# A change to a kernel

A Trainium2 kernel in raw Bass. Each change is traced through the code before it is run; then its result is given, and at the end why.

## The inputs

From the reference program:

~~~python
D_MODEL = 1024
BATCH = 1
SEQ = 256
DEPTH = 2
CHUNK = 64
WINDOW = 128
WIN_CHUNKS = WINDOW // CHUNK
WIN_KEYS = WIN_CHUNKS * CHUNK
ATTN_WIDTH = D_MODEL // 2
POOL_WIDTH = D_MODEL - ATTN_WIDTH
HEAD_DIM = 64
N_Q_HEADS = ATTN_WIDTH // HEAD_DIM
N_KV_HEADS = 2
Q_PER_KV = N_Q_HEADS // N_KV_HEADS
KV_WIDTH = N_KV_HEADS * HEAD_DIM
POOL_WINDOWS = (2, 4, 8, 16)
N_POOL_GROUPS = len(POOL_WINDOWS)
POOL_GROUP_WIDTH = POOL_WIDTH // N_POOL_GROUPS
IN_WIDTH = ATTN_WIDTH + 2 * KV_WIDTH + POOL_WIDTH
D_FF = 2816
N_EXPERTS = 8
TOP_K = 2
N_DENSE = (DEPTH + 1) // 2
N_MOE = DEPTH // 2
RMS_EPS = 1e-6
kernel_name = "hybrid_swa_sink_pool_moe_sandwich"
_drawn_inputs = setup_inputs
def setup_inputs(seed: int = 0) -> dict:
    key = jax.random.key(seed)
    ks = jax.random.split(key, 20)
    f = jnp.float32
    def nrm(k, shape, fan_in):
        return jax.random.normal(k, shape, f) * (fan_in ** -0.5)
    def gain(k, shape):
        return 1.0 + 0.1 * jax.random.normal(k, shape, f)
    return {
        "x": jax.random.normal(ks[0], (BATCH, SEQ, D_MODEL), f),
        "pre_mix_gain": gain(ks[1], (DEPTH, D_MODEL)),
        "w_in": nrm(ks[2], (DEPTH, D_MODEL, IN_WIDTH), D_MODEL),
        "attn_sinks": jax.random.normal(ks[3], (DEPTH, N_Q_HEADS), f),
        "pool_w": nrm(ks[4], (DEPTH, N_POOL_GROUPS, POOL_GROUP_WIDTH, POOL_GROUP_WIDTH), POOL_GROUP_WIDTH),
        "pool_scale": gain(ks[5], (DEPTH, POOL_WIDTH)),
        "attn_out_gain": gain(ks[6], (DEPTH, ATTN_WIDTH)),
        "pool_out_gain": gain(ks[7], (DEPTH, POOL_WIDTH)),
        "w_out": nrm(ks[8], (DEPTH, D_MODEL, D_MODEL), D_MODEL),
        "post_mix_gain": gain(ks[9], (DEPTH, D_MODEL)),
        "pre_ffn_gain": gain(ks[10], (DEPTH, D_MODEL)),
        "post_ffn_gain": gain(ks[11], (DEPTH, D_MODEL)),
        "dense_w_gate": nrm(ks[12], (N_DENSE, D_MODEL, D_FF), D_MODEL),
        "dense_w_up": nrm(ks[13], (N_DENSE, D_MODEL, D_FF), D_MODEL),
        "dense_w_down": nrm(ks[14], (N_DENSE, D_FF, D_MODEL), D_FF),
        "moe_router": nrm(ks[15], (N_MOE, D_MODEL, N_EXPERTS), D_MODEL),
        "moe_w_gate": nrm(ks[16], (N_MOE, N_EXPERTS, D_MODEL, D_FF), D_MODEL),
        "moe_w_up": nrm(ks[17], (N_MOE, N_EXPERTS, D_MODEL, D_FF), D_MODEL),
        "moe_w_down": nrm(ks[18], (N_MOE, N_EXPERTS, D_FF, D_MODEL), D_FF),
    }
def setup_inputs(seed=0):
    import zlib
    import numpy as np
    out = dict(_drawn_inputs(seed))
    spreads = {}
    factors = {}
    for name, (base, spread) in spreads.items():
        noise = np.random.default_rng([zlib.crc32(name.encode()), seed]).standard_normal(out[name].shape)
        drawn = base * np.exp(spread * noise) if base else spread * noise
        out[name] = __import__('jax').numpy.asarray(drawn.astype(out[name].dtype))
    for name, factor in factors.items():
        out[name] = (out[name] * factor).astype(out[name].dtype)
    return out
~~~

## The kernel

This version passes the check below. Parts that the changes do not touch are left out, as marked.

~~~python
from contextlib import ExitStack
import concourse.bass as bass
from concourse import mybir
F32 = mybir.dt.float32
F32R = mybir.dt.float32r
I32 = mybir.dt.int32
ACT = mybir.ActivationFunctionType
ALU = mybir.AluOpType
AX = mybir.AxisListType
P = 128
EPS = 1e-6
CHUNK = 64
HEAD_DIM = 64
N_HEADS = 8
POOL_WINDOWS = (2, 4, 8, 16)
PAD = 16
FAR = 2.0 ** 100
NOT_CHOSEN = -4096.0
PRE_MIX, POOL, ATTN, POST_MIX, PRE_FFN, POST_FFN = range(6)
T_MIX, T_OUT, T_FFN = range(3)
B_GU, B_TP, B_MISC, B_Y = 0, 2, 3, 4
# ... lines 22 to 28 stand in the diff
def build_trunk(nc, x, pre_mix_gain, w_in, attn_sinks, pool_w, pool_scale, attn_out_gain, pool_out_gain, w_out,
                post_mix_gain, pre_ffn_gain, post_ffn_gain, dense_w_gate, dense_w_up, dense_w_down, moe_router,
                moe_w_gate, moe_w_up, moe_w_down, out):
    _, S, D = x.shape
    DEPTH = w_in.shape[0]
    E, _, F = moe_w_gate.shape[1:]
    KT = D // P
    TT = S // P
    FC = 256
    NCH = F // FC
    HALF = D // 2
    NG = len(POOL_WINDOWS)
# ... lines 41 to 63 left out
    PIECES = 2 * NCH
    WIDE = 2 * FC
# ... lines 66 to 93 left out
    with ExitStack() as ctx:
        def sb(name, shape, dt=F32, at=ctx):
            return at.enter_context(nc.sbuf_tensor(name, shape, dt))
        def sem(name):
            return ctx.enter_context(nc.semaphore(name))
        lead = sb("lead", [P, 96])
        raw_gu = sb("raw_gu", [P, 2, KT, 2 * FC])
        raw_d = sb("raw_d", [P, 2, 2, D])
        hi_gu = sb("hi_gu", [P, 2, KT, 2 * FC], F32R)
        lo_gu = sb("lo_gu", [P, 2, KT, 2 * FC], F32R)
# ... lines 104 to 118 left out
        ident = sb("ident", [P, P])
        ident_r = sb("ident_r", [P, P], F32R)
# ... lines 121 to 125 left out
        recip_count = sb("recip_count", [P, NG, PAD])
# ... lines 127 to 135 left out
        bias = sb("bias", [P, TT, N_HEADS, P], F32R, at=mix)
        means0 = sb("means0", [P, NG, P], at=mix)
        means1 = sb("means1", [P, NG, P], at=mix)
# ... lines 139 to 142 left out
        u_rows = sb("u_rows", [P, TT, HALF], at=mix)
        pooled_t = sb("pooled_t", [P, TT, NG, P], at=mix)
# ... lines 145 to 151 left out
        means_prev = sb("means_prev", [P, NG, PAD], at=mix)
        v_rows = sb("v_rows", [P, TT, 2, AW], at=mix)
        v_mid = sb("v_mid", [P, 2, AW], at=mix)
        row_max = sb("row_max", [P, TT, N_HEADS], at=mix)
        top = sb("top", [P, TT, N_HEADS], at=mix)
        neg_top = sb("neg_top", [P, TT, N_HEADS], at=mix)
        sink_gap = sb("sink_gap", [P, TT, N_HEADS], at=mix)
        sink_exp = sb("sink_exp", [P, TT, N_HEADS], at=mix)
        denom_all = sb("denom_all", [P, TT, N_HEADS], at=mix)
        inv_denom = sb("inv_denom", [P, TT, N_HEADS], at=mix)
# ... lines 162 to 167 stand in the diff
            return ps[:, B_SCORES[t] + s // 4, (s % 4) * P:(s % 4 + 1) * P]
        def in_order(keys, t):
# ... lines 170 to 173 left out
        silu = sb("silu", [P, 2, FC])
# ... lines 175 to 202 left out
        before = sb("before", [P, P], F32R)
# ... lines 204 to 214 left out
        slot = sb("slot", [P, 2, TT, E + 1])
# ... lines 216 to 238 left out
        ps = ctx.enter_context(nc.psum_tensor("ps", [P, 8, 512], F32))
# ... lines 240 to 257 left out
        gu_loaded = [[sem(f"gu_loaded{b}_{h}") for h in range(2)] for b in range(2)]
# ... lines 259 to 263 left out
        gu_hi_done = sem("gu_hi_done")
        gu_lo_done = sem("gu_lo_done")
        gu_used = sem("gu_used")
        d_hi_done = sem("d_hi_done")
        d_lo_done = sem("d_lo_done")
        d_used = sem("d_used")
# ... lines 270 to 275 stand in the diff
        root_done = sem("root_done")
        rstd_done = sem("rstd_done")
# ... lines 278 to 285 left out
        u_mm = sem("u_mm")
        q_mm = sem("q_mm")
        k_turned = sem("k_turned")
        kv_copied = sem("kv_copied")
# ... lines 290 to 292 left out
        pooled_mm = sem("pooled_mm")
        pooled_copied = sem("pooled_copied")
# ... lines 295 to 365 left out
        scattered = sem("scattered")
# ... lines 367 to 374 stand in the diff
            gain_plan += [(2, l, POST_FFN)] if l == 0 else [(1, l, PRE_FFN), (0, l, POST_FFN)]
        def gain_of(l, n):
            at = next(i for i, g in enumerate(gain_plan) if g[1:] == (l, n))
# ... lines 378 to 380 left out
        def gain_level(s, fill):
# ... lines 382 to 392 left out
        def piece(parity, h, columns=None):
            if columns is None:
                return (slice(None), parity, slice(h * KT // 2, (h + 1) * KT // 2))
            return (slice(None), parity, slice(None), slice(columns, columns + FC))
# ... lines 397 to 402 stand in the diff
            if m < M_U1A:
                return slot, h, (slice(None), slot, slice(None), slice(h * FC, (h + 1) * FC))
            if m < M_OUT0A:
                return slot, h, (slice(None), slot, slice(h * KT // 2, (h + 1) * KT // 2), slice(0, FC))
            return slot, h, (slice(None), slot, slice(h * KT // 2, (h + 1) * KT // 2))
        def mix_count(l, m):
            return 2 * use_mix(l, 0) + m + 1
        block = ctx.enter_context(nc.Block())
        @block.sync
        def _(sp):
            def free_piece(use, h):
                if not (isinstance(use, int) and use < 2):
                    sp.wait_ge(gu_lo_done, use * 2 + (h - 3))
            W_IN_COLUMNS = {M_KV: HALF, M_U0: HALF + 2 * P, M_Q0: 0, M_Q1: FC, M_U1A: HALF + 4 * P, M_U1B: HALF + 4 * P}
            def load_mix(l, m):
                slot, h, _ = mix_piece(l, m)
                base = 2 * use_mix(l, 0)
# ... lines 420 to 429 left out
                if free > 0:
                    sp.wait_ge(gu_lo_done, free)
                k0, kn = (0, KT) if m < M_U1A else (h * KT // 2, KT // 2)
                if m < M_U1A:
                    to, c0, n = slice(h * FC, (h + 1) * FC), W_IN_COLUMNS[m], FC
                elif m < M_OUT0A:
                    to, c0, n = slice(0, FC), W_IN_COLUMNS[m], FC
                else:
                    to, c0, n = slice(0, WIDE), (m - M_OUT0A) // 2 * WIDE, WIDE
# ... lines 439 to 558 left out
        def _(pool):
            def load_gain(n):
                s, l, what = gain_plan[n]
                fill = gain_of(l, what)[1]
                if fill:
                    _, lf, former = [g for g in gain_plan[:n] if g[0] == s][-1]
# ... lines 565 to 575 left out
                    g = {POST_MIX: post_mix_gain, PRE_FFN: pre_ffn_gain, POST_FFN: post_ffn_gain}[what]
                    pool.dma_start(gains[s][:], wide(g)).then_inc(gain_loaded[s], 16)
# ... lines 578 to 583 stand in the diff
                for s in range(N_HEADS):
# ... lines 585 to 593 stand in the diff
                pool.wait_ge(masks_made, MASKS_FILLED)
                for g, w in enumerate(POOL_WINDOWS):
                    pool.affine_select(out=band[:, g, :], in_=band[:, g, :], compare_op=ALU.is_gt, fill=0.0, base=w,
                                       pattern=[[-1, P]], channel_multiplier=1).then_inc(masks_made, 1)
                    pool.affine_select(out=means_prev[:, g, :], in_=means_prev[:, g, :], compare_op=ALU.is_gt, fill=0.0,
# ... lines 599 to 604 stand in the diff
                pool.tensor_copy(v_mid[0:CHUNK, :, 0:HEAD_DIM], v_rows[0:CHUNK, 1, :, 0:HEAD_DIM]).then_inc(v_mid_ready, 1)
                pool.wait_ge(v_mid_ready, 2 * l + 1)
                pool.tensor_copy(v_mid[CHUNK:P, :, 0:HEAD_DIM], v_rows[CHUNK:P, 0, :, 0:HEAD_DIM]).then_inc(v_mid_ready, 1)
            pool.memset(ident[:], 0.0).then_inc(const_made, 1)
            pool.memset(eps[:], EPS).then_inc(const_made, 1)
            pool.wait_ge(const_made, 2)
            pool.affine_select(out=ident[:], in_=ident[:], compare_op=ALU.not_equal, fill=1.0, base=0,
                               pattern=[[-1, P]], channel_multiplier=1).then_inc(const_made, 1)
# ... lines 613 to 618 stand in the diff
            pool.wait_ge(gu_hi_done, 3)
            for n in (0, 1):
# ... lines 621 to 635 left out
            pool.iota(slot_iota[:], pattern=[[1, P]], base=0, channel_multiplier=0,
                      allow_small_or_imprecise_dtypes=True).then_inc(ffn_const_made, 1)
# ... lines 638 to 640 left out
            pool.iota(tok_iota[:], pattern=[[P, TT], [0, 2]], base=0, channel_multiplier=1,
                      allow_small_or_imprecise_dtypes=True).then_inc(ffn_const_made, 1)
            pool.iota(dest0[:], pattern=[[0, TT], [P, E - 1]], base=1, channel_multiplier=0,
                      allow_small_or_imprecise_dtypes=True).then_inc(ffn_const_made, 1)
            pool.wait_ge(ffn_const_made, 6)
            pool.affine_select(out=before0[:], in_=before0[:], compare_op=ALU.is_gt, fill=0.0, base=0,
                               pattern=[[1, P]], channel_multiplier=-1).then_inc(ffn_const_made, 1)
            pool.affine_select(out=tie[:], in_=tie[:], compare_op=ALU.is_gt, fill=0.0, base=0,
                               pattern=[[1, E], [-1, E]], channel_multiplier=0).then_inc(ffn_const_made, 1)
# ... lines 650 to 678 left out
        def _(act):
# ... lines 680 to 699 left out
            def split_mix(l, m):
                slot, h, at = mix_piece(l, m)
                act.wait_ge(gu_loaded[slot][h], 32 * (use_mix(l, m // 2) // 2 + 1))
                if m in (M_Q0, M_Q1) and l:
                    act.wait_ge(d_used, NCH)
                elif m in (M_U1A, M_U1B):
                    act.wait_ge(kv_mm, TT * (l + 1))
                elif m in (M_OUT0A, M_OUT0B):
                    act.wait_ge(q_mm, 2 * (l + 1))
                elif m in (M_OUT1A, M_OUT1B):
                    act.wait_ge(u_mm, 2 * TT * (l + 1))
                act.copy(hi_gu[at], raw_gu[at]).then_inc(gu_hi_done, 1)
            def split_first(l, j):
# ... lines 713 to 719 left out
                act.copy(hi_gu[at], raw_gu[at]).then_inc(gu_hi_done, 1)
            def norm(idx, src, junk_out, n):
# ... lines 722 to 724 left out
                act.activation(root[:, at], sum_sq[:, at], ACT.Sqrt, scale=1.0 / n,
                               bias=eps[:, 0:1]).then_inc(root_done, 1)
            def norm_by_halves(l, n, t, b, junk_rows=junk_squares, ready=lambda h: None):
# ... lines 728 to 736 left out
                act.activation(sum_sq[:, at], second, ACT.Identity, scale=1.0 / D, bias=eps[:, 0:1]).then_inc(sq_done, 1)
                act.wait_ge(sq_done, idx + 1)
                act.activation(root[:, at], first, ACT.Sqrt, scale=1.0 / D, bias=sum_sq[:, at]).then_inc(root_done, 1)
# ... lines 740 to 756 left out
            def copy_kv(l, t):
                act.wait_ge(kv_mm, TT * l + t + 1)
                r = scale_of(norm_id(l, PRE_MIX, t))
                act.activation(k_rows[:, t, :, :, :], ps[:, B_KV[t], 0:P].rearrange("p (g a d) -> p g a d", g=2, a=1)
                               .broadcast_to([P, 2, 2, HEAD_DIM]), ACT.Copy, scale=r).then_inc(kv_copied, 1)
                act.activation(v_rows[:, t, :, 0:HEAD_DIM], ps[:, B_KV[t], P:2 * P].rearrange("p (g d) -> p g d", g=2),
# ... lines 763 to 774 stand in the diff
                for s in range(N_HEADS):
                    act.activation(probs[t][:, s, :], scores_at(t, s), ACT.Exp,
                                   bias=neg_top[:, t, s:s + 1], scale=HEAD_DIM ** -0.5).then_inc(exp_done, 1)
                act.wait_ge(gap_ready, TT * l + t + 1)
                act.activation(sink_exp[:, t, :], sink_gap[:, t, :], ACT.Exp).then_inc(sink_exp_done, 1)
# ... lines 780 to 783 left out
            def head_norm(l, n, t):
# ... lines 785 to 788 left out
                c0 = HALF if n == POOL else 0
# ... lines 790 to 811 left out
            def mixing(l):
# ... lines 813 to 842 left out
                act.copy(scale_rows[:], ps[:, B_SCALES, 0:S]).then_inc(scales_copied, 1)
                if l == 0:
                    act.copy(gain_cols[:, 2 * KT:3 * KT], ps[:, B_SCALES, S:S + KT]).then_inc(gain_cols_ready, 1)
                act.wait_ge(k_turned, l + 1)
                act.copy(k_t[:], ps[:, B_KT, :].rearrange("p (g s) -> p g s", g=2)).then_inc(k_copied, 1)
                split_mix(l, M_OUT0A)
# ... lines 849 to 864 stand in the diff
                split_mix(l, M_OUT1B)
# ... lines 866 to 882 left out
                act.copy(router[:, :, 0, :], router_raw[:]).then_inc(router_hi_done, 1)
# ... lines 884 to 899 left out
            def network():
                def split_d(c, m):
# ... lines 902 to 905 left out
                    for k in range(2):
                        act.copy(hi_d[:, k, :], raw_d[:, c % 2, k, :]).then_inc(d_hi_done, 1)
                def turn(chunk, to=ht_hi):
                    act.wait_ge(h_turned, chunk + 1)
                    act.copy(to[:], ps[:, B_TP, :].rearrange("p (k s) -> p k s", k=2)).then_inc(ht_hi_done, 1)
# ... lines 911 to 1100 left out
        def _(pe):
# ... lines 1102 to 1138 left out
            def spread_scales(l):
                if l == 0:
                    pe.wait_ge(ffn_rows_loaded, 16)
                    pe.transpose(ps[:, B_SCALES, S:S + KT], gain_rows[0:KT, 1, :], ident[0:KT, 0:KT])
                pe.wait_ge(rstd_done, norm_id(l, PRE_MIX, TT - 1) + 1)
                for t in range(TT):
# ... lines 1145 to 1153 stand in the diff
                return last
            def cols_times(slot, c0, o):
                for k in range(KT):
                    last = mm3(o, hi_gu[:, slot, k, c0:c0 + P], lo_gu[:, slot, k, c0:c0 + P], xt_hi[:, k, :],
                               xt_lo[:, k, :], k == 0, k == KT - 1)
                return last
            def weights_ready(l, m, k):
                if l == 0 and m in (M_KV, M_U0) and k < KT // 2:
                    pe.wait_ge(first_lo, m + 1)
                else:
                    pe.wait_ge(gu_lo_done, mix_count(l, m))
            def kv(l, t, between=None):
                def ready(k):
                    if between and k == KT // 2:
                        between()
                    raw_ready(l, T_MIX, t, k)
# ... lines 1170 to 1183 stand in the diff
                    last = cols_times(use_mix(l, 1) % 2, n * FC + m * P, ps[:, B_Q[n], m * S:(m + 1) * S])
                last.then_inc(q_mm, 1)
            def turn_keys(l):
                pe.wait_ge(kv_copied, 2 * TT * (l + 1))
                for g in range(2):
                    for t in range(TT):
                        last = pe.transpose(in_order(ps[:, B_KT, g * S:(g + 1) * S], t),
# ... lines 1191 to 1196 left out
            def score_products(l, t):
                for m in range(4):
                    for r in range(2):
# ... lines 1200 to 1205 left out
                        for c, own in enumerate((keys[:, CHUNK:3 * CHUNK], in_order(keys, 1))):
                            at = slice(c * CHUNK, (c + 1) * CHUNK)
                            last = pe.matmul(scores_at(t, 4 * r + m)[at], q_t[rows64, m, P + c * CHUNK:P + (c + 1) * CHUNK],
                                             own, start=False, stop=True, skip_group_check=True)
                last.then_inc(scores_mm, 1)
            def turn_probs(l, t):
                pe.wait_ge(exp_done, N_HEADS * (TT * l + t + 1))
                for s in range(N_HEADS):
                    last = pe.transpose(scores_at(t, s), probs[t][:, s, :], ident[:])
                last.then_inc(probs_turned, 1)
            def attend(l, t):
                pe.wait_ge(probs_copied_a, TT * l + t + 1)
                pe.wait_ge(probs_copied_v, TT * l + t + 1)
                if t:
# ... lines 1220 to 1231 stand in the diff
                for g in range(NG):
                    c = slice(g * P, (g + 1) * P)
                    o = ps[:, B_POOLED[t], c]
                    last = pe.matmul(o, u_rows[:, t, c], (means0, means1)[t][:, g, :], start=True, stop=t == 0)
                    if t:
                        last = pe.matmul(o[:, 0:PAD], u_rows[:, 0, c], means_prev[:, g, :], start=False, stop=True)
                last.then_inc(pooled_mm, 1)
            def pool_products(l, t):
                pe.wait_ge(pooled_copied, TT * l + t + 1)
                pe.wait_ge(pool_w_loaded, 16 * (l + 1))
                if t:
                    pe.wait_ge(pool_scaled, TT * l + 1)
                for g in range(NG):
                    last = pe.matmul(ps[:, B_POOL_OUT, g * P:(g + 1) * P], pooled_t[:, t, g, :], pool_w_sb[:, g, :],
                                     start=True, stop=True)
                last.then_inc(pool_mm, 1)
            def out_products(l, t, n, after):
                slot = use_mix(l, W_IN_USES + n) % 2
                a = slice(t * P, (t + 1) * P)
                for k in range(KT):
                    if t == 0 and k % (KT // 2) == 0:
                        pe.wait_ge(gu_lo_done, mix_count(l, M_OUT0A + 2 * n + k // (KT // 2)))
# ... lines 1254 to 1264 left out
            def mixing(l):
                if l == 0:
                    pe.wait_ge(zeros_warm, 1)
                    warm(4)
                    turn_raw(l, T_MIX, 0, turn_gains)
                    warm(4)
# ... lines 1271 to 1276 stand in the diff
                    kv(l, 1)
                q(l, 0)
                spread_scales(l)
                turn_keys(l)
# ... lines 1281 to 1287 stand in the diff
                score_biases(0)
# ... lines 1289 to 1305 stand in the diff
                out_products(l, 0, 1, {0: lambda: turn_rows(l, T_OUT, 1)})
# ... lines 1307 to 1341 left out
            def all_piece(j, t, between=None):
                hi, lo = flat_piece(hi_gu, piece_slot(0, j)), flat_piece(lo_gu, piece_slot(0, j))
                a = slice(t * P, (t + 1) * P)
                pe.wait_ge(gu_lo_done, piece_of(0, 0, j) + (PIECE0 + 1))
# ... lines 1346 to 1642 left out
            pe.wait_ge(const_made, 4)
# ... lines 1644 to 1654 left out
        def _(dve):
            steps = [0]
            def link(ins):
                steps[0] += 1
                ins.then_inc(vec_step, 1)
                dve.wait_ge(vec_step, steps[0])
            def split_gu(use, parity, h, columns=None):
                dve.wait_ge(gu_hi_done, use * 2 + (h + 1))
                at = piece(parity, h, columns)
                dve.tensor_tensor(lo_gu[at], raw_gu[at], hi_gu[at].bitcast(F32), ALU.subtract
                                  ).then_inc(gu_lo_done, 1)
            def split_mix(l, m):
                dve.wait_ge(gu_hi_done, mix_count(l, m))
# ... lines 1668 to 1673 stand in the diff
                if half == 0:
                    dve.wait_ge(first_hi, m + 1)
                else:
                    dve.wait_ge(gu_hi_done, mix_count(0, m))
                dve.tensor_tensor(lo_gu[at], raw_gu[at], hi_gu[at].bitcast(F32), ALU.subtract
                                  ).then_inc(first_lo if half == 0 else gu_lo_done, 1)
# ... lines 1680 to 1698 left out
            def scale_of(idx):
                at = norm_column(idx)
                dve.wait_ge(root_done, idx + 1)
                dve.reciprocal(rstd[:, at], root[:, at]).then_inc(rstd_done, 1)
# ... lines 1703 to 1710 left out
            def pre_norm(l, n, t):
                s, fill = gain_of(l, n)
                r = scale_of(norm_id(l, n, t))
                dve.wait_ge(gain_loaded[s], gain_level(s, fill))
                dve.scalar_tensor_tensor(rows[:, t, :], x_res[:, t, :], r, gains[s][:], ALU.mult, ALU.mult
                                         ).then_inc(rows_ready, 1)
            def weighted_halves(l, n, t, b, to=rows):
                s, fill = gain_of(l, n)
                dve.wait_ge(gain_loaded[s], gain_level(s, fill))
                for h in range(2):
# ... lines 1721 to 1723 left out
                    dve.tensor_tensor(to[:, t, cols], ps[:, b + h, :], gains[s][:, cols], ALU.mult).then_inc(vec_step, 1)
# ... lines 1725 to 1735 left out
            def post_norm(l, n, t, src):
                s, fill = gain_of(l, n)
                r = scale_of(norm_id(l, n, t))
# ... lines 1739 to 1762 stand in the diff
                link(dve.tensor_reduce(row_max[:, t, :], banks(B_SCORES[t], 2).rearrange("p (s k) -> p s k", k=P), AX.X,
                                       ALU.max))
                sink = sinks[:, l, :].rearrange("p (m r) -> p r m", r=2)
                by = lambda x: x[:, t, :].rearrange("p (r m) -> p r m", r=2)
                link(dve.scalar_tensor_tensor(by(top), by(row_max), HEAD_DIM ** -0.5, sink, ALU.mult, ALU.max))
                dve.tensor_scalar(neg_top[:, t, :], top[:, t, :], -1.0, None, ALU.mult).then_inc(top_ready, 1)
                dve.tensor_tensor(by(sink_gap), sink, by(top), ALU.subtract).then_inc(gap_ready, 1)
# ... lines 1770 to 1773 left out
            def attention_out(l, t):
                dve.wait_ge(attn_mm, TT * l + t + 1)
                dve.wait_ge(sink_exp_done, TT * l + t + 1)
                mixed = ps[:, B_ATTN[t]:B_ATTN[t] + 2, 0:4 * AW].rearrange("p r (m c) -> p r m c", c=AW)
                by = lambda x: x[:, t, :].rearrange("p (r m) -> p r m", r=2)
                link(dve.tensor_tensor(by(denom_all), mixed[:, :, :, HEAD_DIM], by(sink_exp), ALU.add))
                link(dve.reciprocal(inv_denom[:, t, :], denom_all[:, t, :]))
                dve.tensor_tensor(rows[:, t, 0:HALF].rearrange("p (m r d) -> p m r d", r=2, d=HEAD_DIM),
# ... lines 1782 to 1787 stand in the diff
                dve.wait_ge(pool_mm, TT * l + t + 1)
                dve.tensor_tensor(rows[:, t, HALF:D], ps[:, B_POOL_OUT, :], gains[s][:, 0:HALF], ALU.mult
                                  ).then_inc(pool_scaled, 1)
            def head_norm(l, n, t):
                s, fill = gain_of(l, ATTN)
                dve.wait_ge(gain_loaded[s], gain_level(s, fill))
                c0 = HALF if n == POOL else 0
# ... lines 1795 to 1801 left out
            def mixing(l):
                if l == 0:
# ... lines 1804 to 1811 left out
                    split_mix(l, M_Q0)
# ... lines 1813 to 1819 stand in the diff
                    raw_low(l, T_MIX, 0, 1)
                    post_halves(0, POST_FFN, 1, B_Y + 2)
                    split_mix(l, M_Q0)
# ... lines 1823 to 1826 left out
                    split_mix(l, M_Q1)
                split_mix(l, M_U1A)
                split_mix(l, M_U1B)
                copy_q(l, 0)
# ... lines 1831 to 1847 stand in the diff
                split_mix(l, M_OUT1B)
# ... lines 1849 to 1876 left out
            def first_hidden(idx):
                _, t, place = FIRST_HIDDEN[idx]
                dve.wait_ge(silu_done, idx + 1)
                dve.scalar_tensor_tensor(hidden[:, place, :], ps[:, FIRST_BANKS[idx], FC:2 * FC], ffn_scale(t),
                                         silu[:, place, :], ALU.mult, ALU.mult).then_inc(h_done, 1)
            def ffn_scale(t):
                return rstd[:, norm_column(norm_id(0, PRE_FFN, t))]
            def network():
                def split_d(c, chunk, between=None):
                    for k in range(2):
# ... lines 1887 to 1892 left out
                        dve.tensor_tensor(lo, raw_d[:, c % 2, k, :], hi.bitcast(F32), ALU.subtract).then_inc(d_lo_done, 1)
# ... lines 1894 to 2070 left out
            def experts():
# ... lines 2072 to 2106 left out
                for n in range(2):
                    ks = slice(n * 4, (n + 1) * 4)
                    dve.wait_ge(last_hi_done, n + 1)
                    dve.scalar_tensor_tensor(half_of(xt_lo, 0)[:, ks, :], ps[:, B_Y + n, :].rearrange("p (k s) -> p k s", k=4),
                                             slot_gate[:, 0:1], half_of(xt_hi, 0)[:, ks, :].bitcast(F32), ALU.mult,
                                             ALU.subtract).then_inc(last_lo_done, 1)
# ... lines 2113 to 2118 left out
            def finish(t):
                s, fill = gain_of(1, POST_FFN)
                dve.tensor_tensor(rows[:, t, :], acc[:, t, :], gains[s][:], ALU.mult).then_inc(gained, 1)
# ... lines 2122 to 2124 left out
            def overflow_experts():
# ... lines 2126 to 2129 left out
                with dve.Fori(0, E // 2) as i:
                    for q in (E, E + 1):
# ... lines 2132 to 2137 left out
                        dve.tensor_tensor(half_of(xt_lo, q % 2), banks(B_HT, 2).rearrange("p (k s) -> p k s", k=KT),
                                          half_of(xt_hi, q % 2).bitcast(F32), ALU.subtract).then_inc(over_lo_done, 1)
# ... lines 2140 to 2148 left out
                        for t in range(TT):
                            dve.wait_ge(scattered, e * TT + (t + 1))
                            dve.scalar_tensor_tensor(acc[:, t, :], banks(B_HT, 2), gates[:, t, bass.ds(e, 1)],
                                                     acc[:, t, :], ALU.mult, ALU.add).then_inc(expert_added, 1)
                dve.wait_ge(expert_added, TT * E)
# ... lines 2154 to 2163 stand in the diff
                    network()
            count = experts()
# ... lines 2166 to 2189 left out
~~~

## The check

Each version is built for the chip and then run in the instruction-level simulator with its race detector on. The run must end, and the outputs must be finite and agree with the reference within bounds. A version can fail by a data race, a semaphore race, a deadlock, NaN or inf, wrong values, a read of memory that it has not written, or a refusal by the build. The simulator fills memory that was never written with NaN and refuses most reads of bytes that still belong to an earlier tile.

## Change 1, to the kernel above

~~~diff
--- before.py
+++ after.py
@@ -22,7 +22,7 @@
 B_HT, B_XG = 6, 7
 B_LOGITS, B_PLACES, B_COUNTS, B_ALL, B_XG0 = 4, 4, 7, ((0, 1), (5, 6)), (3, 7)
 B_XT = {T_MIX: (2, 4), T_OUT: (4, 6), T_FFN: (4, 6)}
-B_KV, B_U, B_Q, B_KT, B_POOLED, B_POOL_OUT = (0, 2), (1, 0), (3, 7), 6, (1, 0), 1
+B_KV, B_U, B_Q, B_KT, B_POOLED, B_POOL_OUT = (0, 2), (1, 3), (4, 7), 6, (1, 0), 1
 B_WARM, B_GAIN_COLS, B_SCALES = 0, 7, 5
 B_SCORES, B_ATTN, B_OUT = (4, 6), (4, 2), (0, 2)
 AW = HEAD_DIM + 1
@@ -162,6 +162,7 @@
         mix.close()
         probs = (probs0, probs1)
         far = u_rows[:, 0, 0:TT * P].rearrange("p (t s) -> p t s", t=TT)
+        opposite = pooled_t[:, 0].rearrange("p g s -> p (g s)")[:, 0:TT * P].rearrange("p (t s) -> p t s", t=TT)
         slope_row = u_rows[:, 0, TT * P:TT * P + N_HEADS]
         band = u_rows[:, 1, :].rearrange("p (g s) -> p g s", g=NG)
         def scores_at(t, s):
@@ -270,6 +271,7 @@
         const_made = sem("const_made")
         masks_made = sem("masks_made")
         attn_const_made = sem("attn_const_made")
+        counts_inverted = sem("counts_inverted")
         v_mid_ready = sem("v_mid_ready")
         ffn_const_made = sem("ffn_const_made")
         sq_done = sem("sq_done")
@@ -367,8 +369,9 @@
         expert_added = sem("expert_added")
         out_stored = sem("out_stored")
         FINAL = TT * (2 * DEPTH - 1)
-        MASKS_FILLED = 2 + NG + N_HEADS + 3
+        MASKS_FILLED = 7 + NG + N_HEADS + 2
         MASKS = MASKS_FILLED + 2 * NG
+        ATTN_CONSTS = 7 + NG
         gain_plan = []
         for l in range(DEPTH):
             gain_plan += [(1, l, ATTN), (2, l, POOL), (0, l, POST_MIX)]
@@ -397,6 +400,7 @@
         FIRST_BANKS = (B_GU, B_GU + 1, B_MISC, B_GU + 1)
         FIRST_HIDDEN = [(0, 0, 1), (1, 0, 0), (0, 1, 1), (1, 1, 1)]
         U_ORDER = [(0, 0), (1, 0), (0, 1), (1, 1)]
+        EARLY, LATE = range(KT // 2), range(KT // 2, KT)
         M_KV, M_U0, M_Q0, M_Q1, M_U1A, M_U1B, M_OUT0A, M_OUT0B, M_OUT1A, M_OUT1B = range(2 * MIX_USES)
         def mix_piece(l, m):
             slot, h = use_mix(l, m // 2) % 2, m % 2
@@ -578,6 +582,8 @@
             def make_masks():
                 pool.iota(far, pattern=[[0, TT], [-1, P]], base=0, channel_multiplier=1,
                           allow_small_or_imprecise_dtypes=True).then_inc(masks_made, 1)
+                pool.iota(opposite, pattern=[[0, TT], [1, P]], base=0, channel_multiplier=-1,
+                          allow_small_or_imprecise_dtypes=True).then_inc(masks_made, 1)
                 pool.memset(band[:], 1.0).then_inc(masks_made, 1)
                 for g, w in enumerate(POOL_WINDOWS):
                     pool.memset(means_prev[:, g, :], 1.0 / w).then_inc(masks_made, 1)
@@ -585,9 +591,16 @@
                     h = (s % 4) * 2 + s // 4
                     slope = 2.0 ** (-8.0 * (h + 1) / N_HEADS)
                     pool.memset(slope_row[:, s:s + 1], -slope * HEAD_DIM ** 0.5).then_inc(masks_made, 1)
-                pool.wait_ge(masks_made, 2 + NG + N_HEADS)
+                pool.wait_ge(masks_made, 3 + NG + N_HEADS)
+                pool.affine_select(out=far, in_=far, compare_op=ALU.is_gt, fill=0.0, base=0,
+                                   pattern=[[0, TT], [-1, P]], channel_multiplier=1).then_inc(masks_made, 1)
+                pool.affine_select(out=opposite, in_=opposite, compare_op=ALU.is_gt, fill=0.0, base=0,
+                                   pattern=[[0, TT], [1, P]], channel_multiplier=-1).then_inc(masks_made, 1)
                 pool.affine_select(out=band[:], in_=band[:], compare_op=ALU.is_gt, fill=0.0, base=1,
                                    pattern=[[0, NG], [1, P]], channel_multiplier=-1).then_inc(masks_made, 1)
+                pool.wait_ge(masks_made, 6 + NG + N_HEADS)
+                pool.tensor_tensor(far, far, opposite, ALU.add).then_inc(masks_made, 1)
+                pool.wait_ge(masks_made, 7 + NG + N_HEADS)
                 pool.memset(far[0:CHUNK, 0, CHUNK:P], FAR).then_inc(masks_made, 1)
                 pool.iota(far[0:CHUNK, 1, CHUNK:P], pattern=[[-1, CHUNK]], base=P - CHUNK, channel_multiplier=1,
                           allow_small_or_imprecise_dtypes=True).then_inc(masks_made, 1)
@@ -599,6 +612,26 @@
                                        base=w - P, pattern=[[-1, PAD]], channel_multiplier=1).then_inc(masks_made, 1)
                 pool.memset(v_rows[:, :, :, HEAD_DIM:AW], 1.0).then_inc(masks_made, 1)
                 pool.memset(v_mid[:, :, HEAD_DIM:AW], 1.0).then_inc(masks_made, 1)
+            def make_constants():
+                pool.tensor_copy(ident_r[:], ident[:]).then_inc(attn_const_made, 1)
+                pool.wait_ge(masks_made, MASKS + 2)
+                for g, w in enumerate(POOL_WINDOWS):
+                    pool.tensor_scalar(means1[:, g, :], band[:, g, :], 1.0 / w, None, ALU.mult).then_inc(attn_const_made, 1)
+                pool.wait_ge(attn_const_made, 1 + NG)
+                own = ident[:].rearrange("p (a s) -> p a s", a=1).broadcast_to([P, NG, P])
+                pool.tensor_tensor(means1[:], means1[:], own, ALU.subtract).then_inc(attn_const_made, 1)
+                pool.wait_ge(attn_const_made, 2 + NG)
+                by_head = slope_row.rearrange("p (s a) -> p s a", a=1).broadcast_to([P, N_HEADS, P])
+                for t in range(TT):
+                    pool.tensor_tensor(bias[:, t, :, :], far[:, t:t + 1, :].broadcast_to([P, N_HEADS, P]), by_head, ALU.mult
+                                       ).then_inc(attn_const_made, 1)
+                pool.tensor_copy(means0[:], means1[:]).then_inc(attn_const_made, 1)
+                pool.wait_ge(attn_const_made, 5 + NG)
+                pool.wait_ge(counts_inverted, 1)
+                pool.tensor_tensor(means0[:, :, 0:PAD], band[:, :, 0:PAD], recip_count[:], ALU.mult).then_inc(attn_const_made, 1)
+                pool.wait_ge(attn_const_made, 6 + NG)
+                own = ident[:, 0:PAD].rearrange("p (a s) -> p a s", a=1).broadcast_to([P, NG, PAD])
+                pool.tensor_tensor(means0[:, :, 0:PAD], means0[:, :, 0:PAD], own, ALU.subtract).then_inc(attn_const_made, 1)
             def gather_values(l):
                 pool.wait_ge(masks_made, MASKS + 2)
                 pool.wait_ge(kv_copied, 2 * TT * (l + 1))
@@ -613,6 +646,7 @@
             pool.iota(recip_count[:], pattern=[[0, NG], [1, PAD]], base=1, channel_multiplier=0,
                       allow_small_or_imprecise_dtypes=True).then_inc(const_made, 1)
             make_masks()
+            make_constants()
             pool.dma_start(sinks[:].rearrange("p l h -> p (l h)"),
                            attn_sinks.rearrange("(a l) h -> a (l h)", a=1).broadcast_to([P, DEPTH * N_HEADS])
                            ).then_inc(sinks_loaded, 16)
@@ -763,12 +797,12 @@
                                ACT.Copy, scale=r).then_inc(kv_copied, 1)
             def copy_u(l, t):
                 act.wait_ge(u_mm, 2 * TT * l + U_ORDER.index((1, t)) + 1)
-                act.wait_ge(attn_const_made, 1)
+                act.wait_ge(attn_const_made, ATTN_CONSTS)
                 act.activation(u_rows[:, t, :], ps[:, B_U[t], :], ACT.Copy, scale=scale_of(norm_id(l, PRE_MIX, t))
                                ).then_inc(u_copied, 1)
-            def copy_pooled(l, t):
-                act.wait_ge(pooled_mm, TT * l + t + 1)
-                act.copy(pooled_t[:, t, :, :], ps[:, B_POOLED[t], :].rearrange("p (g s) -> p g s", g=NG)
+            def copy_pooled_end(l):
+                act.wait_ge(pooled_mm, TT * l + 2)
+                act.copy(pooled_t[:, 1, :, :], ps[:, B_POOLED[1], :].rearrange("p (g s) -> p g s", g=NG)
                          ).then_inc(pooled_copied, 1)
             def softmax(l, t):
                 act.wait_ge(top_ready, TT * l + t + 1)
@@ -849,16 +883,15 @@
                 copy_u(l, 0)
                 split_mix(l, M_OUT0B)
                 softmax(l, 0)
-                copy_pooled(l, 0)
+                softmax(l, 1)
                 copy_probs(l, 0)
-                softmax(l, 1)
-                copy_u(l, 1)
                 act.activation(spare[:, 1:2], eps[:, 0:1], ACT.Sqrt)
                 head_norm(l, POOL, 0)
                 head_norm(l, ATTN, 0)
-                copy_pooled(l, 1)
+                copy_u(l, 1)
                 copy_probs(l, 1)
                 transposed(l, T_OUT, 0)
+                copy_pooled_end(l)
                 split_mix(l, M_OUT1A)
                 head_norm(l, POOL, 1)
                 head_norm(l, ATTN, 1)
@@ -1145,9 +1178,9 @@
                     r = rstd[:, norm_column(norm_id(l, PRE_MIX, t))]
                     last = pe.transpose(ps[:, B_SCALES, t * P:(t + 1) * P], r.broadcast_to([P, P]), ident[:])
                 last.then_inc(scales_spread, 1)
-            def tokens_times(l, slot, c0, t, o, ready):
+            def tokens_times(l, slot, c0, t, o, ready, ks=range(KT)):
                 a = slice(t * P, (t + 1) * P)
-                for k in range(KT):
+                for k in ks:
                     ready(k)
                     last = mm3(o, xt_hi[:, k, a], xt_lo[:, k, a], hi_gu[:, slot, k, c0:c0 + FC],
                                lo_gu[:, slot, k, c0:c0 + FC], k == 0, k == KT - 1)
@@ -1170,14 +1203,16 @@
                     if t == 0 and k % (KT // 2) == 0:
                         weights_ready(l, M_KV, k)
                 tokens_times(l, use_mix(l, 0) % 2, 0, t, ps[:, B_KV[t], 0:FC], ready).then_inc(kv_mm, 1)
-            def u(l, n, t, between=None):
+            def u(l, n, t, between=None, ks=range(KT)):
                 def ready(k):
                     if between and k == KT // 2:
                         between()
                     if (n, t) == (0, 0) and k % (KT // 2) == 0:
                         weights_ready(l, M_U0, k)
                 slot = use_mix(l, 2 * n) % 2
-                tokens_times(l, slot, (FC, 0)[n], t, ps[:, B_U[t], n * FC:(n + 1) * FC], ready).then_inc(u_mm, 1)
+                last = tokens_times(l, slot, (FC, 0)[n], t, ps[:, B_U[t], n * FC:(n + 1) * FC], ready, ks)
+                if KT - 1 in ks:
+                    last.then_inc(u_mm, 1)
             def q(l, n):
                 pe.wait_ge(gu_lo_done, mix_count(l, (M_Q0, M_Q1)[n]))
                 for m in range(2):
@@ -1220,12 +1255,9 @@
                     pe.wait_ge(v_mid_ready, 2 * (l + 1))
                 for s in range(N_HEADS):
                     o = ps[:, B_ATTN[t] + s // 4, (s % 4) * AW:(s % 4 + 1) * AW]
-                    if t == 0:
-                        last = pe.matmul(o, probs[t][:, s, :], v_rows[:, 0, s % 4 // 2, :], start=True, stop=True)
-                        continue
-                    for c, v in enumerate((v_mid[:, s % 4 // 2, :], v_rows[:, 1, s % 4 // 2, :])):
+                    for c, v in enumerate(((v_rows[:, 0], v_rows[:, 0]), (v_mid[:], v_rows[:, 1]))[t]):
                         at = slice(c * CHUNK, (c + 1) * CHUNK)
-                        last = pe.matmul(o[at], probs[t][:, s, at], v, start=True, stop=True)
+                        last = pe.matmul(o[at], probs[t][:, s, at], v[:, s % 4 // 2, :], start=True, stop=True)
                 last.then_inc(attn_mm, 1)
             def pool_means(l, t):
                 pe.wait_ge(u_copied, TT * l + t + 1)
@@ -1271,6 +1303,7 @@
                     kv(l, 0, lambda: turn_raw(l, T_MIX, 1))
                     kv(l, 1)
                     u(l, 0, 0)
+                    u(l, 0, 1, ks=EARLY)
                 else:
                     kv(l, 0)
                     u(l, 0, 0, lambda: turn_raw(l, T_MIX, 1))
@@ -1281,7 +1314,7 @@
                 q(l, 1)
                 pe.wait_ge(gu_lo_done, mix_count(l, M_U1B))
                 u(l, 1, 0)
-                pe.wait_ge(attn_const_made, 1)
+                pe.wait_ge(attn_const_made, ATTN_CONSTS)
                 pe.wait_ge(masks_made, MASKS + 2)
                 pe.wait_ge(k_copied, l + 1)
                 pe.wait_ge(q_copied, 2 * (l + 1))
@@ -1289,17 +1322,17 @@
                 score_biases(1)
                 score_products(l, 0)
                 score_products(l, 1)
-                u(l, 0, 1)
+                u(l, 0, 1, ks=LATE if l == 0 else range(KT))
                 pool_means(l, 0)
                 turn_probs(l, 0)
                 pool_products(l, 0)
+                attend(l, 0)
                 u(l, 1, 1)
-                attend(l, 0)
-                pool_means(l, 1)
                 turn_probs(l, 1)
                 turn_rows(l, T_OUT, 0)
+                pool_means(l, 1)
+                attend(l, 1)
                 pool_products(l, 1)
-                attend(l, 1)
                 xt_ready(l, T_OUT, 0)
                 out_products(l, 0, 0, {})
                 pe.wait_ge(pool_scaled, TT * (l + 1))
@@ -1668,6 +1701,13 @@
                 at = mix_piece(l, m)[2]
                 dve.tensor_tensor(lo_gu[at], raw_gu[at], hi_gu[at].bitcast(F32), ALU.subtract
                                   ).then_inc(gu_lo_done, 1)
+            def split_half_of(l, m, half):
+                dve.wait_ge(gu_hi_done, mix_count(l, m))
+                slot, h, _ = mix_piece(l, m)
+                at = (slice(None), slot, slice(h * KT // 2 + 2 * half, h * KT // 2 + 2 * half + 2))
+                split = dve.tensor_tensor(lo_gu[at], raw_gu[at], hi_gu[at].bitcast(F32), ALU.subtract)
+                if half:
+                    split.then_inc(gu_lo_done, 1)
             def split_half(m, half):
                 slot, h, _ = mix_piece(0, m)
                 at = (slice(None), slot, slice(half * KT // 2, (half + 1) * KT // 2), slice(h * FC, (h + 1) * FC))
@@ -1739,24 +1779,10 @@
                 dve.wait_ge(gain_loaded[s], gain_level(s, fill))
                 link(dve.scalar_tensor_tensor(rows[:, t, :], src, r, gains[s][:], ALU.mult, ALU.mult))
                 dve.tensor_tensor(x_res[:, t, :], x_res[:, t, :], rows[:, t, :], ALU.add).then_inc(x_updated, 1)
-            def make_constants():
-                link(dve.tensor_scalar(recip_count[:, 0, :], recip_count[:, 0, :], float(POOL_WINDOWS[0]), None, ALU.min))
-                for g, w in enumerate(POOL_WINDOWS[1:], 1):
+            def invert_counts():
+                for g, w in enumerate(POOL_WINDOWS):
                     link(dve.tensor_scalar(recip_count[:, g, :], recip_count[:, g, :], float(w), None, ALU.min))
-                link(dve.reciprocal(recip_count[:], recip_count[:]))
-                dve.tensor_copy(ident_r[:], ident[:])
-                dve.wait_ge(masks_made, MASKS)
-                link(dve.scalar_tensor_tensor(far, far, -1.0, far, ALU.mult, ALU.max))
-                by_head = slope_row.rearrange("p (s a) -> p s a", a=1).broadcast_to([P, N_HEADS, P])
-                for t in range(TT):
-                    dve.tensor_tensor(bias[:, t, :, :], far[:, t:t + 1, :].broadcast_to([P, N_HEADS, P]), by_head, ALU.mult)
-                for g, w in enumerate(POOL_WINDOWS):
-                    link(dve.scalar_tensor_tensor(means1[:, g, :], band[:, g, :], 1.0 / w, ident[:], ALU.mult, ALU.subtract))
-                link(dve.tensor_copy(means0[:], means1[:]))
-                own = ident[:, 0:PAD].rearrange("p (a s) -> p a s", a=1).broadcast_to([P, NG, PAD])
-                link(dve.tensor_tensor(means0[:, :, 0:PAD], band[:, :, 0:PAD], recip_count[:], ALU.mult))
-                dve.tensor_tensor(means0[:, :, 0:PAD], means0[:, :, 0:PAD], own, ALU.subtract
-                                  ).then_inc(attn_const_made, 1)
+                dve.reciprocal(recip_count[:], recip_count[:]).then_inc(counts_inverted, 1)
             def attention_max(l, t):
                 dve.wait_ge(scores_mm, TT * l + t + 1)
                 dve.wait_ge(sinks_loaded, 16)
@@ -1782,6 +1808,10 @@
                                   mixed[:, :, :, 0:HEAD_DIM].rearrange("p r m d -> p m r d"),
                                   inv_denom[:, t, :].rearrange("p (r m a) -> p m r a", r=2, a=1)
                                   .broadcast_to([P, 4, 2, HEAD_DIM]), ALU.mult).then_inc(attn_scaled, 1)
+            def copy_pooled_start(l):
+                dve.wait_ge(pooled_mm, TT * l + 1)
+                dve.tensor_copy(pooled_t[:, 0, :, :], ps[:, B_POOLED[0], :].rearrange("p (g s) -> p g s", g=NG)
+                                ).then_inc(pooled_copied, 1)
             def pool_out(l, t):
                 s, fill = gain_of(l, POOL)
                 dve.wait_ge(gain_loaded[s], gain_level(s, fill))
@@ -1813,7 +1843,6 @@
                     scale_of(norm_id(l, PRE_MIX, 0))
                     scale_of(norm_id(l, PRE_MIX, 1))
                     split_mix(l, M_Q1)
-                    make_constants()
                 else:
                     post_halves(0, POST_FFN, 0, B_Y)
                     raw_low(l, T_MIX, 0, 0)
@@ -1831,17 +1860,19 @@
                 copy_q(l, 1)
                 split_mix(l, M_OUT0A)
                 attention_max(l, 0)
-                split_mix(l, M_OUT0B)
                 attention_max(l, 1)
+                split_half_of(l, M_OUT0B, 0)
+                copy_pooled_start(l)
                 copy_probs(l, 0)
                 pool_out(l, 0)
                 attention_out(l, 0)
                 head_norm(l, POOL, 0)
                 head_norm(l, ATTN, 0)
+                split_half_of(l, M_OUT0B, 1)
                 copy_probs(l, 1)
                 low_part(l, T_OUT, 0)
+                attention_out(l, 1)
                 pool_out(l, 1)
-                attention_out(l, 1)
                 split_mix(l, M_OUT1A)
                 head_norm(l, POOL, 1)
                 head_norm(l, ATTN, 1)
@@ -2154,10 +2185,11 @@
                 for t in range(TT):
                     finish(t)
             dve.memset(hi_gu[:, 1, KT - 1, :].bitcast(F32), 0.0).then_inc(zeros_warm, 1)
+            dve.wait_ge(const_made, 4)
+            invert_counts()
             dve.wait_ge(gain_cols_turned, 1)
             dve.tensor_copy(gain_cols[:, 0:2 * KT], ps[:, B_GAIN_COLS, 0:2 * KT]).then_inc(gain_cols_ready, 1)
             dve.wait_ge(gain_cols_ready, 1)
-            dve.wait_ge(const_made, 4)
             for l in range(DEPTH):
                 mixing(l)
                 if l == 0:
~~~

### Trace

1. Hunks in order.
- Banks: `B_U` (1,0)→(1,3), `B_Q` (3,7)→(4,7).
- New view `opposite` inside `pooled_t[:, 0]`, 256 columns.
- New semaphore `counts_inverted`; `MASKS_FILLED` 17→21; `ATTN_CONSTS` = 11; `EARLY`, `LATE` k ranges.
- `make_masks`: iota of `opposite`, two affine_selects, one add, new `masks_made` waits.
- `make_constants` moves to GpSimd, counting on `attn_const_made`; called after `make_masks()`.
- ACT: `copy_u` waits for 11; `copy_pooled` becomes `copy_pooled_end` (t=1 only); `mixing` reordered.
- PE: `ks` argument in `tokens_times` and `u`; `attend` uses half matmuls for both t; `u(0,0,1)` split into EARLY and LATE; reorder.
- DVE: `split_half_of`, `invert_counts`, `copy_pooled_start`; reorder; `const_made` wait moved up.

2. Does `masks_made` add up? Fills: far 1, opposite 1, band 1, NG 4, heads 8 = 15 = `3 + NG + N_HEADS`. Three selects give 18 = `6 + NG + N_HEADS`. The add gives 19 = `7 + NG + N_HEADS`. Memset and iota give 21 = `MASKS_FILLED`. Eight selects give `MASKS` = 29, two memsets give 31 = `MASKS + 2`. Each wait equals everything issued before it, so no other set of increments meets it.

3. Values of `far`. The iota holds p − s; the select with the same pattern keeps p − s > 0 and fills 0. `opposite` holds s − p, kept where positive. The sum is |p − s|. The old code took the absolute value after the `FAR` memset and the second iota. That iota holds 64 + p − j with p, j in 0..63, range 1..127, and `FAR` is positive, so both were unchanged by it. Same values.

4. `attn_const_made`: ident_r 1, four scalings 5 (`1 + NG`), subtract 6 (`2 + NG`), two bias and the means0 copy 9 (`5 + NG`), mult 10, subtract 11 = `ATTN_CONSTS`. `ident` is read after waits on `masks_made` in the same queue; the `ident` select increments `const_made`, not `masks_made`. Is `pool.tensor_copy(ident_r[:], ident[:])` ordered after `pool.affine_select(out=ident[:] ...)`? The printed GpSimd code has `pool.wait_ge(const_made, 2)` before the select and no wait for 3 or 4 after it. Only `masks_made` waits lie between. The Trainium skill, GPSIMD Engine Reference, states that consecutive Pool instructions are no barrier between cores and that a core takes the next instruction after finishing its own share; core k serves the same 16 partitions in both. The select, the copy and the subtracts use the same partitions of `ident`, and the later `masks_made` increments complete only after every core has passed the select. The order holds through those completions, with no direct semaphore edge; a residual risk.

5. Legality. All GpSimd operands are SBUF. `ident_r` and `bias` are `F32R` outputs now written by GpSimd; the Trainium skill does not say whether that is refused. `counts_inverted`: DVE waits `const_made` 4 (memset, memset, select, iota), inverts, increments; GpSimd waits 1. DVE needs nothing from `make_constants` before that, so no cycle.

6. `opposite` against `copy_pooled_start`. DVE writes `pooled_t[:, 0]` after `pooled_mm` 1, which PE gives after `pe.wait_ge(attn_const_made, ATTN_CONSTS)`. Ordered. `copy_u` overwrites `far` and `band` only after 11.

7. Split `u(0,0,1)`, bank `B_U[1]` = 3, columns 0:256. EARLY k=0..3 starts the group, no increment. Between EARLY and LATE the printed PE work writes bank 4 (`q` 0), 5 (scales), 6 (keys), 7 (`q` 1), 1 (`u(l,1,0)`), 4–7 (scores). Nothing starts in bank 3, so the written bits survive. `u_mm` increments come as (0,0), (1,0), (0,1), (1,1), equal to `U_ORDER`.

8. Are the weights of LATE still there? They are `hi_gu[:, slot0, 4:8, 256:512]` with `slot = use_mix(l, 0) % 2`. `M_U1A`/`M_U1B` (m=4,5, use 2, same slot) write columns 0:FC only. `M_OUT0*` (use 3) takes the other slot, assuming consecutive `use_mix` values; its body is left out. `M_OUT1A` waits `u_mm` 4. Safe, and the position of the late part is unchanged.

9. Bank 3 against `attend(l, 1)`: `B_ATTN[1]` = 2 covers banks 2 and 3. ACT `copy_u(l, 1)` reads bank 3 and increments `u_copied`. PE runs `pool_means(l, 1)`, which waits `u_copied` 2l+2, before `attend(l, 1)`. Closed by that wait. EARLY writes bank 3 after `B_XT[T_MIX]` (2, 4) transposes: tile 0 may use banks 2 and 3; `kv(l, 0)` calls `raw_ready(l, T_MIX, t, k)` for every k first, so the copies out have been waited for, body left out. For l=1, `u(1,0,1)` writes bank 3 long after `kv`.

10. Bank 4 for `q(l, 0)`, columns 0:512. Tile 1's transposes sit from bank 4; `kv(l, 1)` precedes `q(l, 0)` in both branches and waits `raw_ready` for t=1. `score_biases(0)` writes bank 4 after `pe.wait_ge(q_copied, 2 * (l + 1))`. Both sides ordered. The scales go to bank 5, a different bank from bank 4.

11. Bank 1. `pool_means(l, 0)` writes after `u_copied`; DVE copies it out after `pooled_mm`; `pool_products(l, 0)` waits `pooled_copied` 2l+1. Could ACT's increment meet that value? `copy_pooled_end` waits `pooled_mm` 2l+2, issued by PE after that wait. Only DVE can meet it. `pool_products(l, 1)` waits 2l+2 and `pool_scaled`. Bank 0: `pool_means(l, 1)` writes, ACT copies, `out_products(l, 0, 0)` follows `pool_products(l, 1)`.

12. `attend(l, 0)` writes banks 4,5 after both probs copies of t=0. ACT `softmax(l, 1)` reads 6,7 and now stands before ACT's `copy_probs(l, 0)`. `turn_probs(l, 1)` writes 6,7 after `exp_done`; DVE's max of those banks precedes `top_ready`. The halves write disjoint quadrants with `start=True, stop=True`, both with `v_rows[:, 0]`: same product as before.

13. `split_half_of(l, M_OUT0B, ·)`: h=1, k 4:6 then 6:8, together the old 4:8. Only half 1 increments; DVE's queue is strict FIFO by the Trainium skill, PSUM — Partial Sum Buffer, and the count stays between OUT0A and OUT1A. Half 0 has no increment of its own; its completion is implied by later DVE increments.

14. Deadlock walk. DVE: max 0, max 1, split half (ACT's OUT0B split waits `q_mm` only; its load waits an earlier `gu_lo_done`, lines left out), pooled copy (PE `pool_means` 0 needs `copy_u(l, 0)`, early). ACT: softmax 0, 1, probs 0, norms, `copy_u(l, 1)` (needs `u(l,1,1)`, after `attend(l, 0)`), probs 1, `transposed`. PE `turn_rows` needs DVE head norms, which need ACT norms issued before `copy_u`. `attend(l, 1)` needs probs copies 1 and `v_mid_ready`; DVE `low_part`, `attention_out` 1, `pool_out` 1 follow PE's order. No cycle. `turn_rows(l, T_OUT, 0)` into banks 4,5 follows `attention_out(l, 0)` through the head norms.

15. Weighing. Counts, banks and values close on the printed lines. The riskiest new access is the open accumulation in bank 3 and its reuse by `attend(l, 1)`, closed by `pe.wait_ge(u_copied, TT * l + t + 1)` in `pool_means(l, 1)`. Remaining risks are the `ident` read of step 4 and the `F32R` outputs of step 5. The forecast is a pass.

Verdict before the run: it passes the check (chance of passing: 62 in 100).

### Result

The version passed the check. It also gave the right result on a Trainium2 chip.

## Why change 1 passed

A near version failed with a data race:

~~~text
PsumBankConflict: PSUM bank conflict (core 0): Activation READ(ps) and the earlier PE WRITE(ps) both use PSUM bank 0, partitions 0-31, and nothing orders them: the earlier instruction is PE instruction #109 and engine Activation is only synchronized with PE instructions through #49.
Prior Instruction I-4203 :  PE Matmult out=[dt.float32@ps_set+256:[[4096, 128], [1, 256]]] in=[dt.float32r@hi_gu_set+1792:[[8192, 128], [1, 256]], dt.float32r@xt_lo_set+896:[[2048, 128], [1, 128]]] start_tensor_calc=False stop_tensor_calc=False tile_size=(128, 128) tile_position=(0, 0) 
[cut]
~~~

From that version to this one:

~~~diff
--- before.py
+++ after.py
@@ -23,5 +23,5 @@
 B_LOGITS, B_PLACES, B_COUNTS, B_ALL, B_XG0 = 4, 4, 7, ((0, 1), (5, 6)), (3, 7)
 B_XT = {T_MIX: (2, 4), T_OUT: (4, 6), T_FFN: (4, 6)}
-B_KV, B_U, B_Q, B_KT, B_POOLED, B_POOL_OUT = (0, 2), (1, 0), (3, 7), 6, (1, 0), 1
+B_KV, B_U, B_Q, B_KT, B_POOLED, B_POOL_OUT = (0, 2), (1, 3), (4, 7), 6, (1, 0), 1
 B_WARM, B_GAIN_COLS, B_SCALES = 0, 7, 5
 B_SCORES, B_ATTN, B_OUT = (4, 6), (4, 2), (0, 2)
@@ -1211,6 +1211,5 @@
                         weights_ready(l, M_U0, k)
                 slot = use_mix(l, 2 * n) % 2
-                at = n ^ t
-                last = tokens_times(l, slot, (FC, 0)[n], t, ps[:, B_U[t], at * FC:(at + 1) * FC], ready, ks)
+                last = tokens_times(l, slot, (FC, 0)[n], t, ps[:, B_U[t], n * FC:(n + 1) * FC], ready, ks)
                 if KT - 1 in ks:
                     last.then_inc(u_mm, 1)
@@ -1264,9 +1263,9 @@
                 pe.wait_ge(u_copied, TT * l + t + 1)
                 for g in range(NG):
-                    own, former = (slice(n * P, (n + 1) * P) for n in (g ^ 2 * t, g))
-                    o = ps[:, B_POOLED[t], g * P:(g + 1) * P]
-                    last = pe.matmul(o, u_rows[:, t, own], (means0, means1)[t][:, g, :], start=True, stop=t == 0)
+                    c = slice(g * P, (g + 1) * P)
+                    o = ps[:, B_POOLED[t], c]
+                    last = pe.matmul(o, u_rows[:, t, c], (means0, means1)[t][:, g, :], start=True, stop=t == 0)
                     if t:
-                        last = pe.matmul(o[:, 0:PAD], u_rows[:, 0, former], means_prev[:, g, :], start=False, stop=True)
+                        last = pe.matmul(o[:, 0:PAD], u_rows[:, 0, c], means_prev[:, g, :], start=False, stop=True)
                 last.then_inc(pooled_mm, 1)
             def pool_products(l, t):
~~~

The most exposed new access is `u(l, 0, 1, ks=EARLY)`. It starts the group of tile 1 right after `u(l, 0, 0)` and leaves it open until `LATE`. In the near version `B_U` was (1, 0) and `at = n ^ t` gave 1, so these matmuls wrote columns 256:512 of bank 0. ACT's `copy_kv(l, 0)` reads columns 0:256 of `B_KV[0]`, also bank 0, after `act.wait_ge(kv_mm, TT * l + t + 1)`, which covers only `kv(l, 0)`. PE does not wait on `kv_copied` until `turn_keys`.

The message fits this. I-4203 writes 256 columns at `ps_set+256` in bank 0 from `xt_lo_set+896`, which is k = 3 of tile 1 (3·256 + 128), the last k of `EARLY`. The ACT reader is not named; it is likely `copy_kv(l, 0)`.

The deciding rule is in the Trainium skill, PSUM — Partial Sum Buffer: two engines in one bank and quadrant collide even at disjoint columns. The message agrees with it. The line `B_U` = (1, 3) moves the early group out of bank 0. `B_Q` = (4, 7) keeps `q(l, 0)` from starting a group in bank 3 and clearing its written bits. The kernel before the change also had `B_U[1]` = 0, but there `u(l, 0, 1)` ran after `pe.wait_ge(kv_copied, ...)` in `turn_keys`.

The trace in hindsight. Steps 7, 9 and 10 decided it. They show that bank 3 holds the open group undisturbed, that `u_copied` orders `attend(l, 1)`, and that bank 4 is free for `q(l, 0)`. The trace never tested the early writes against `copy_kv`, the pair behind the near failure. Step 8 rested on the left-out `use_mix`, steps 9 and 10 on `raw_ready`, and step 14 on the left-out load waits. The run settles both open doubts: the build accepted the `F32R` outputs from GpSimd (step 5), the race detector accepted the `ident` read (step 4), and the chip run gave the right result.

To carry over. When part of a matmul group is issued earlier, list every engine that may still read its PSUM bank at the new position, other columns included, and find the PE wait that orders each read. Then check that no `start=True` matmul lands in that bank before the group closes.
